# Semaphore waits pruned in the evacuation, FFN and attention stages, with the hidden-buffer counter rebased by one

A Trainium2 kernel in raw Bass, reviewed for correctness before it was run.

## The reference

~~~python
import jax, jax.numpy as jnp
from jax import lax
import numpy as np
D_MODEL = 2048
BATCH = 1
SEQ = 256
DEPTH = 2
N_MIXERS = 2
EPS = 1e-6
CHUNK = 128
GMLP_WIDTH = D_MODEL
GMLP_GROUP = 128
GMLP_GROUPS = GMLP_WIDTH // GMLP_GROUP
HEAD_DIM = 128
HEADS_PER_GROUP = D_MODEL // 256
DILATION_CONFIGS = ((128, 1), (512, 4), (2048, 16))
N_DIL = len(DILATION_CONFIGS)
ATTN_WIDTH = HEADS_PER_GROUP * HEAD_DIM
QKV_WIDTH = 3 * N_DIL * ATTN_WIDTH
ROT_DIM = HEAD_DIM // 4
ROPE_THETA = 500000.0
FFN_DIM = 5632
CONV_WIDTH = 3
kernel_name = "hybrid_gmlp_dilated_attn_convffn"
def rms_norm(x, g):
    xf = x.astype(jnp.float32)
    y = xf * lax.rsqrt(jnp.mean(xf * xf, axis=-1, keepdims=True) + EPS)
    return (y * g.astype(jnp.float32)).astype(x.dtype)
def layer_norm(x, g, b):
    xf = x.astype(jnp.float32)
    mu = jnp.mean(xf, axis=-1, keepdims=True)
    xc = xf - mu
    var = jnp.mean(xc * xc, axis=-1, keepdims=True)
    y = xc * lax.rsqrt(var + EPS) * g.astype(jnp.float32) + b.astype(jnp.float32)
    return y.astype(x.dtype)
def rotary_tables(seq):
    pos = jnp.arange(seq, dtype=jnp.float32)
    inv = jnp.float32(ROPE_THETA) ** (-jnp.arange(0, ROT_DIM, 2, dtype=jnp.float32) / ROT_DIM)
    ang = pos[:, None] * inv[None, :]
    return jnp.cos(ang), jnp.sin(ang)
def apply_partial_rope(t, cos, sin):
    half = ROT_DIM // 2
    c = cos[None, :, None, None, :].astype(t.dtype)
    s = sin[None, :, None, None, :].astype(t.dtype)
    t1 = t[..., :half]
    t2 = t[..., half:ROT_DIM]
    return jnp.concatenate([t1 * c - t2 * s, t1 * s + t2 * c, t[..., ROT_DIM:]], axis=-1)
def gmlp_chunk_mixer(h, w_in, ln_g, ln_b, w_s, b_s, w_out):
    B, S, _ = h.shape
    z = jax.nn.gelu(h @ w_in)
    u, v = jnp.split(z, 2, axis=-1)
    v = layer_norm(v, ln_g, ln_b)
    vc = v.reshape(B, S // CHUNK, CHUNK, GMLP_GROUPS, GMLP_GROUP)
    causal = jnp.tril(jnp.ones((CHUNK, CHUNK), dtype=bool))
    ws = jnp.where(causal[None], w_s, 0).astype(v.dtype)
    mixed = jnp.einsum('gts,bnsgc->bntgc', ws, vc) + b_s.T[None, None, :, :, None].astype(v.dtype)
    return (u * mixed.reshape(B, S, GMLP_WIDTH)) @ w_out
def dilated_group_attention(q, k, v, window, dilation):
    B, S, H, E = q.shape
    d = dilation
    wb = window // dilation
    L = S // d
    nb = -(-L // wb)
    Lp = nb * wb
    pad_end = ((0, 0), (0, Lp - L), (0, 0), (0, 0), (0, 0))
    pad_front = ((0, 0), (wb, 0), (0, 0), (0, 0), (0, 0))
    def strided(t):
        return jnp.pad(t.reshape(B, L, d, H, E), pad_end)
    def context(t):
        tp = jnp.pad(t, pad_front).reshape(B, nb + 1, wb, d, H, E)
        return jnp.concatenate([tp[:, :-1], tp[:, 1:]], axis=2)
    qb = strided(q).reshape(B, nb, wb, d, H, E)
    kc = context(strided(k))
    vc = context(strided(v))
    s = jnp.einsum('bnqrhe,bnkrhe->bnrhqk', qb, kc).astype(jnp.float32) * (HEAD_DIM ** -0.5)
    qi = jnp.arange(wb)[:, None]
    kj = jnp.arange(2 * wb)[None, :]
    dist = wb + qi - kj
    band = (dist >= 0) & (dist <= wb)
    key_sub = jnp.arange(nb)[:, None] * wb - wb + jnp.arange(2 * wb)[None, :]
    mask = band[None] & (key_sub >= 0)[:, None, :]
    s = jnp.where(mask[None, :, None, None], s, -jnp.inf)
    m = jnp.max(s, axis=-1, keepdims=True)
    p = jnp.exp(s - m)
    den = jnp.sum(p, axis=-1, keepdims=True)
    lse = (m + jnp.log(den))[..., 0]
    o = jnp.einsum('bnrhqk,bnkrhe->bnqrhe', p / den, vc.astype(jnp.float32))
    o = o.reshape(B, Lp, d, H, E)[:, :L].reshape(B, S, H, E)
    lse = jnp.transpose(lse, (0, 1, 4, 2, 3)).reshape(B, Lp, d, H)[:, :L].reshape(B, S, H)
    return o, lse
def dilated_attention_mixer(h, w_qkv, w_o, cos, sin):
    B, S, _ = h.shape
    qkv = (h @ w_qkv).reshape(B, S, 3, N_DIL, HEADS_PER_GROUP, HEAD_DIM)
    q = apply_partial_rope(qkv[:, :, 0], cos, sin)
    k = apply_partial_rope(qkv[:, :, 1], cos, sin)
    v = qkv[:, :, 2]
    outs, lses = [], []
    for g, (window, dilation) in enumerate(DILATION_CONFIGS):
        o_g, l_g = dilated_group_attention(q[:, :, g], k[:, :, g], v[:, :, g], window, dilation)
        outs.append(o_g)
        lses.append(l_g)
    wts = jax.nn.softmax(jnp.stack(lses), axis=0)
    o = jnp.einsum('gbsh,gbshe->bshe', wts, jnp.stack(outs))
    return o.reshape(B, S, ATTN_WIDTH).astype(h.dtype) @ w_o
def conv_ffn(h, w_gate, w_up, conv_w, conv_b, w_down):
    g = h @ w_gate
    g = lax.conv_general_dilated(
        g, conv_w[:, None, :].astype(g.dtype), window_strides=(1,),
        padding=[(CONV_WIDTH - 1, 0)], dimension_numbers=('NWC', 'WIO', 'NWC'),
        feature_group_count=FFN_DIM) + conv_b.astype(g.dtype)
    return (jax.nn.silu(g) * (h @ w_up)) @ w_down
def setup_inputs(seed: int = 0) -> dict:
    key = jax.random.key(seed)
    ks = jax.random.split(key, 24)
    n_a = (DEPTH + 1) // 2
    n_b = DEPTH // 2
    f32 = jnp.float32
    def dense(k, shape, fan_in):
        return jax.random.normal(k, shape, f32) * (fan_in ** -0.5)
    def gain(k, shape):
        return 1.0 + 0.02 * jax.random.normal(k, shape, f32)
    return {
        "x": jax.random.normal(ks[0], (BATCH, SEQ, D_MODEL), f32),
        "a_ln": gain(ks[1], (n_a, D_MODEL)),
        "a_w_in": dense(ks[2], (n_a, D_MODEL, 2 * GMLP_WIDTH), D_MODEL),
        "a_sgu_ln_g": gain(ks[3], (n_a, GMLP_WIDTH)),
        "a_sgu_ln_b": 0.02 * jax.random.normal(ks[4], (n_a, GMLP_WIDTH), f32),
        "a_w_s": dense(ks[5], (n_a, GMLP_GROUPS, CHUNK, CHUNK), CHUNK),
        "a_b_s": gain(ks[6], (n_a, GMLP_GROUPS, CHUNK)),
        "a_w_out": dense(ks[7], (n_a, GMLP_WIDTH, D_MODEL), GMLP_WIDTH),
        "b_ln": gain(ks[8], (n_b, D_MODEL)),
        "b_w_qkv": dense(ks[9], (n_b, D_MODEL, QKV_WIDTH), D_MODEL),
        "b_w_o": dense(ks[10], (n_b, ATTN_WIDTH, D_MODEL), ATTN_WIDTH),
        "ffn_ln": gain(ks[11], (DEPTH, D_MODEL)),
        "ffn_w_gate": dense(ks[12], (DEPTH, D_MODEL, FFN_DIM), D_MODEL),
        "ffn_w_up": dense(ks[13], (DEPTH, D_MODEL, FFN_DIM), D_MODEL),
        "ffn_conv_w": dense(ks[14], (DEPTH, CONV_WIDTH, FFN_DIM), CONV_WIDTH),
        "ffn_conv_b": 0.02 * jax.random.normal(ks[15], (DEPTH, FFN_DIM), f32),
        "ffn_w_down": dense(ks[16], (DEPTH, FFN_DIM, D_MODEL), FFN_DIM),
        "final_ln": gain(ks[17], (D_MODEL,)),
    }
def reference(x, a_ln, a_w_in, a_sgu_ln_g, a_sgu_ln_b, a_w_s, a_b_s, a_w_out,
              b_ln, b_w_qkv, b_w_o, ffn_ln, ffn_w_gate, ffn_w_up, ffn_conv_w,
              ffn_conv_b, ffn_w_down, final_ln):
    cos, sin = rotary_tables(x.shape[1])
    h = x
    for i in range(DEPTH):
        j = i // N_MIXERS
        if i % N_MIXERS == 0:
            h = h + gmlp_chunk_mixer(rms_norm(h, a_ln[j]), a_w_in[j], a_sgu_ln_g[j],
                                     a_sgu_ln_b[j], a_w_s[j], a_b_s[j], a_w_out[j])
        else:
            h = h + dilated_attention_mixer(rms_norm(h, b_ln[j]), b_w_qkv[j], b_w_o[j], cos, sin)
        h = h + conv_ffn(rms_norm(h, ffn_ln[i]), ffn_w_gate[i], ffn_w_up[i],
                         ffn_conv_w[i], ffn_conv_b[i], ffn_w_down[i])
    return rms_norm(h, final_ln)
_drawn_inputs = setup_inputs
def setup_inputs(seed=0):
    import zlib
    import numpy as np
    out = dict(_drawn_inputs(seed))
    spreads = {}
    factors = {'a_ln': 3.035,
     'a_sgu_ln_g': 7.091,
     'a_sgu_ln_b': 6.998,
     'a_b_s': 4.583,
     'b_ln': 8.0,
     'ffn_ln': 3.277,
     'ffn_conv_b': 4.669,
     'final_ln': 2.82}
    for name, (base, spread) in spreads.items():
        noise = np.random.default_rng([zlib.crc32(name.encode()), seed]).standard_normal(out[name].shape)
        drawn = base * np.exp(spread * noise) if base else spread * noise
        out[name] = __import__('jax').numpy.asarray(drawn.astype(out[name].dtype))
    for name, factor in factors.items():
        out[name] = (out[name] * factor).astype(out[name].dtype)
    return out
~~~

## The kernel before

This version passed the check below.

Parts that the change does not touch are left out, as marked.

~~~python
from contextlib import ExitStack
import numpy as np
import concourse.bass as bass
from concourse import mybir
F32 = mybir.dt.float32
F32R = mybir.dt.float32r
ACT = mybir.ActivationFunctionType
ALU = mybir.AluOpType
AX_X = mybir.AxisListType.X
P = 128
S = 256
D = 2048
KT = D // P
FFN = 5632
FB = FFN // P
HEADS = 8
GROUPS = 3
E = 128
CHUNK = 128
EPS = 1e-6
ROT = E // 4
HALF = ROT // 2
THETA = 500000.0
DILATIONS = ((128, 1), (512, 4), (2048, 16))
MASKED = -1e30
UT = 8
RING = 4
AHEAD = 2
UC = UT * P
U_V = 0
U_U = U_V + KT * KT // UT
U_AO = U_U + KT * KT // UT
U_F0 = U_AO + KT * KT // UT
U_D0 = U_F0 + 2 * FB * KT // UT
U_QKV = U_D0 + KT * FB // UT
HEAD_UNITS = 3 * GROUPS * KT // UT
U_WO = U_QKV + HEADS * HEAD_UNITS
U_F1 = U_WO + KT * HEADS // UT
U_D1 = U_F1 + 2 * FB * KT // UT
UNITS = U_D1 + KT * FB // UT
P_V = 0
P_U = P_V + KT // 2
P_AO = P_U + KT // 2
P_F0 = P_AO + KT // 2
P_D0 = P_F0 + FB
P_WO = P_D0 + KT // 2
P_F1 = P_WO + KT // 2
P_D1 = P_F1 + FB
C_ALN, C_SG, C_SB, C_BLN = 0, KT, 2 * KT, 3 * KT
C_FLN = 4 * KT
C_FIN = 6 * KT
C_CONV = 7 * KT
VECS = C_CONV + 2 * 4 * FB
GAINS = {0: C_ALN, 1: C_FLN, 2: C_BLN, 3: C_FLN + KT}
NORM_PAIRS = KT // 2
# ... lines 56 to 65 left out
SC = Q0 + GROUPS * S
def trunk(nc, w_stream, x_t, vecs_d, ws_t, bs_row, mask_d, rope_d, out_t):
    with ExitStack() as ctx:
        def sb(name, shape, dt=F32):
            return ctx.enter_context(nc.sbuf_tensor(name, shape, dt))
        def sem(name):
            return ctx.enter_context(nc.semaphore(name))
# ... lines 73 to 77 left out
        X = sb("X", [P, KT, 2 * S], F32R)
# ... lines 79 to 89 left out
        act_g = sb("act_g", [P, S])
        hidden = sb("hidden", [P, S])
        ident = sb("ident", [P, P])
        arena_at = nc.sbuf_base
        arena_bytes = FB * 2 * S * 4
        sb("arena", [P, FB * 2 * S])
        def place(name, at, shape, dt=F32):
            assert at + int(np.prod(shape[1:])) * 4 <= arena_bytes
            return nc.alloc_sbuf_tensor_at(name, shape, dt, offset=arena_at + at)
        hid = place("hid", 0, [P, FB, 2 * S], F32R)
        BLK = S * 4
        V = place("V", 0, [P, KT, S])
        U = place("U", KT * BLK, [P, KT, S])
        GX = place("GX", 2 * KT * BLK, [P, KT, 2 * S], F32R)
        at = 4 * KT * BLK
        WS = place("WS", at, [P, KT, P])
        BS = place("BS", at + 8 * BLK, [P, KT, P])
# ... lines 107 to 111 left out
        OX = place("OX", 0, [P, HEADS, 2 * S], F32R)
        at = HEADS * 2 * BLK
        QK = [place(f"QK{i}", at + i * 6 * BLK, [P, GROUPS, 2, S]) for i in range(2)]
        at += 12 * BLK
        VT = [place(f"VT{i}", at + i * 3 * BLK, [P, GROUPS, 2, P]) for i in range(2)]
# ... lines 117 to 128 left out
        Y = nc.alloc_sbuf_tensor_at("Y", [P, KT, S], F32, offset=x_at)
        acc = [ctx.enter_context(nc.psum_tensor(f"acc{i}", [P, 2, 2 * S], F32)) for i in range(2)]
        sc_ps = ctx.enter_context(nc.psum_tensor("sc_ps", [P, 3, 512], F32))
        sc_flat = sc_ps[:, :, :].rearrange("p b c -> p (b c)")
        misc = ctx.enter_context(nc.psum_tensor("misc", [P, 512], F32))
# ... lines 134 to 151 left out
        hcopied = sem("hcopied")
        pair_summed = sem("pair_summed")
        pair_taken = sem("pair_taken")
        x_hi = sem("x_hi")
        x_ready = sem("x_ready")
# ... lines 157 to 161 left out
        rinv_ready = sem("rinv_ready")
        gelued = sem("gelued")
        v_added = sem("v_added")
        mean_ready = sem("mean_ready")
# ... lines 166 to 183 left out
        tap0 = sem("tap0")
        silued = sem("silued")
        hid_made = sem("hid_made")
        hid_hi = sem("hid_hi")
        hid_ready = sem("hid_ready")
        qk_hcopied = sem("qk_hcopied")
        qk_summed = sem("qk_summed")
# ... lines 191 to 200 left out
        vh_ready = sem("vh_ready")
        scored = sem("scored")
        masked = sem("masked")
        maxed = sem("maxed")
        exped = sem("exped")
        rsum_inv = sem("rsum_inv")
        normed = sem("normed")
        p_turned = sem("p_turned")
        pt_ready = sem("pt_ready")
        attended = sem("attended")
        o_hi = sem("o_hi")
        o_ready = sem("o_ready")
        y_ready = sem("y_ready")
        y_done = sem("y_done")
# ... lines 215 to 234 left out
        def _(pool):
# ... lines 236 to 267 left out
            for p in range(KT // 2):
                pool.wait_ge(gelued, p + 1)
                if p:
                    pool.wait_ge(v_added, p)
# ... lines 272 to 283 left out
            for j in range(KT // 2):
                pool.wait_ge(gelued, P_U + j + 1)
                pool.wait_ge(mix_ready, 2 * j + 2)
                nc.gpsimd.tensor_tensor(U[:, 2 * j:2 * j + 2, :], U[:, 2 * j:2 * j + 2, :],
                                        V[:, 2 * j:2 * j + 2, :], ALU.mult).then_inc(gated, 1)
            norm_sums(1, KT // 2)
            norm_sums(2, KT // 2)
            pool.wait_ge(units_done, U_QKV)
            pool.dma_start(rope[:, :, :], rope_d).then_inc(rope_landed, 16)
            pool.dma_start(mask[:, :], mask_d).then_inc(mask_landed, 16)
            nc.gpsimd.memset(swap[:, :, :], 0.0).then_inc(swap_clear, 1)
            norm_sums(3, KT // 2)
            norm_sums(4, KT // 2)
        @block.scalar
        def _(act):
            def split_step(first, s, rounds=0):
                c = first + s + AHEAD
                slot, q = c % RING, rounds + c // RING
                act.wait_ge(raw_landed[slot], 16 * q + 16)
                wait_pos(act, units_done, RING * rounds + (c + 1 - RING))
                nc.scalar.activation(w_hi[slot][:, :], raw[slot][:, :], ACT.Copy).then_inc(hi_ready, 1)
            def settled():
                act.wait_ge(vecs_landed, 16)
            def high_copy(pair, s, done):
                act.wait_ge(units_done, done)
                wait_pos(act, pair_summed, pair)
                nc.scalar.activation(hc[:, :, :], acc[s][:, :, 0:S], ACT.Copy).then_inc(hcopied, 1)
            def square_pair(n, pr):
                nc.scalar.activation(sq[:, :, :], h[:, pair_of(pr), :], ACT.Square).then_inc(squared, 1)
            def norm_pair(n, pr):
                wait_pos(act, ss_added, NORM_PAIRS * n + pr)
                settled()
                for b in range(2):
                    nc.scalar.activation(X[:, 2 * pr + b, 0:S], h[:, 2 * pr + b, :], ACT.Copy,
                                         scale=vecs[:, one(GAINS[n] + 2 * pr + b)]).then_inc(x_hi, 1)
                square_pair(n, pr)
            def rms(n):
                act.wait_ge(ms_ready, n + 1)
                nc.scalar.activation(std[:, :], misc[:, 0:S], ACT.Sqrt, bias=eps[:, :]).then_inc(rms_ready, 1)
            def gelu_evac(pair, pr, stage, s, dst, done):
                if stage == 0:
                    high_copy(pair, s, done)
                if stage == 1:
                    act.wait_ge(pair_taken, pair + 1)
                    settled()
                    nc.scalar.activation(dst[:, pair_of(pr), :], gu[:, :, 2:S + 2], ACT.Gelu_apprx_tanh)\
                        .then_inc(gelued, 1)
            def residual(n, pair, pr, stage, s, done):
                if stage == 0:
                    high_copy(pair, s, done)
                if stage == 1:
                    act.wait_ge(pair_taken, pair + 1)
                    if n < 4:
                        norm_pair(n, pr)
                    else:
                        act.wait_ge(ss_added, NORM_PAIRS * n + pr)
                        for b in range(2):
                            nc.scalar.activation(Y[:, 2 * pr + b, :], h[:, 2 * pr + b, :], ACT.Copy,
                                                 scale=vecs[:, one(C_FIN + 2 * pr + b)]).then_inc(y_ready, 1)
                        square_pair(n, pr)
            def ffn_evac(layer, pair, j, stage, s, done):
                f = FB * layer + j
                cv = C_CONV + 4 * FB * layer
                if stage == 0:
                    high_copy(pair, s, done)
                if stage == 1:
                    act.wait_ge(pair_taken, pair + 1)
                    wait_pos(act, silued, f)
                    settled()
                    nc.scalar.activation(conv[:, :], gu[:, 0, 2:S + 2], ACT.Identity,
                                         bias=vecs[:, one(cv + 3 * FB + j)],
                                         scale=vecs[:, one(cv + 2 * FB + j)]).then_inc(tap2, 1)
                if stage == 2:
                    act.wait_ge(tap0, f + 1)
                    wait_pos(act, hid_made, f)
                    nc.scalar.activation(act_g[:, :], conv[:, :], ACT.Silu).then_inc(silued, 1)
                if stage == 3:
                    act.wait_ge(hid_made, f + 1)
                    settled()
                    nc.scalar.activation(hid[:, j, 0:S], hidden[:, :], ACT.Copy).then_inc(hid_hi, 1)
            def ffn(layer, u0, p0, ud, pd):
                rms(1 + 2 * layer)
                with act.Fori(0, FB // 2) as i:
                    for s in range(4, 12):
                        c = s // 4 - 1
                        split_step(u0, s, rounds=2 * i)
                        ffn_evac(layer, p0 + 2 * i + c, 2 * i + c, s % 4, c, u0 + 8 * i + 4 * (c + 1))
                def down(i, s, split):
                    c = s // 11 - 1
                    if split:
                        split_step(ud, s, rounds=11 * i)
                    if c >= 0 and s % 11 < 2:
                        residual(2 + 2 * layer, pd + 4 * i + c, 4 * i + c, s % 11, c % 2, ud + 44 * i + 11 * (c + 1))
                if layer == 0:
                    with act.Fori(0, 2) as i:
                        for s in range(4, 48):
# ... lines 380 to 402 left out
            with act.Fori(0, KT // 4) as i:
                for s in range(4, 12):
                    c = s // 4 - 1
                    split_step(U_V, s, rounds=2 * i)
                    gelu_evac(P_V + 2 * i + c, 2 * i + c, s % 4, c, V, U_V + 8 * i + 4 * (c + 1))
            for k in range(4, KT * KT // UT + 4):
                split_step(U_U, k)
                j = k // 4 - 1
                if j == 6 and k % 4 == 1:
                    act.wait_ge(ln_added, 8)
                gelu_evac(P_U + j, j, k % 4, j % 2, U, U_U + 4 * (j + 1))
                if 5 <= k < 9:
                    c = k - 5
# ... lines 416 to 440 left out
                    act.wait_ge(units_done, U_QKV + HEAD_UNITS * h_ + 6 * g + 4)
                    wait_pos(act, vh_summed, gi)
                    nc.scalar.activation(hc[:, :, :], acc[0][:, :, 0:S], ACT.Copy).then_inc(qk_hcopied, 1)
                if stage == 1:
                    act.wait_ge(qk_taken, gi + 1)
                    act.wait_ge(swap_clear, 1)
                    wait_pos(act, roped, gi)
                    nc.scalar.activation(swap[0:HALF, :, :], QK[par][2 * HALF:3 * HALF, g, :, :], ACT.Copy)\
                        .then_inc(swapped, 1)
                    nc.scalar.activation(swap[2 * HALF:3 * HALF, :, :], QK[par][0:HALF, g, :, :], ACT.Copy)\
                        .then_inc(swapped, 1)
            def v_evac(h_, g):
                gi = GROUPS * h_ + g
                act.wait_ge(units_done, U_QKV + HEAD_UNITS * h_ + 6 * g + 6)
                act.wait_ge(qk_summed, gi + 1)
                nc.scalar.activation(hc[:, 0, :], acc[1][:, 0, 0:S], ACT.Copy).then_inc(vh_hcopied, 1)
            def v_turn(h_, g, par):
                gi = GROUPS * h_ + g
                act.wait_ge(vh_turned, gi + 1)
                if g == 0:
                    wait_pos(act, attended, h_ - 1)
                nc.scalar.activation(VT[par][:, g, :, :].rearrange("p a b -> p (a b)"), misc[:, S:2 * S], ACT.Copy)\
                    .then_inc(vh_ready, 1)
            def softmax_exp(h_):
                for t, (a, b, _) in enumerate(score_parts):
                    act.wait_ge(maxed, 2 * h_ + t + 1)
                    nc.scalar.activation(sm[:, a:b], sm[:, a:b], ACT.Exp, bias=nmax[:, t:t + 1],
                                         accum_out=rsum[:, t:t + 1]).then_inc(exped, 1)
            def p_turn(h_):
                act.wait_ge(p_turned, h_ + 1)
                wait_pos(act, attended, h_)
                for a, b, c in score_parts:
                    nc.scalar.activation(pt[:, a:b], sc_flat[:, c:c + b - a], ACT.Copy).then_inc(pt_ready, 1)
            def head_out(h_):
                act.wait_ge(attended, h_ + 1)
                settled()
                nc.scalar.activation(OX[:, h_, 0:S], acc[1][:, 1, 0:S], ACT.Copy).then_inc(o_hi, 1)
            def head_step(h_, par, t, before, rounds=0, c0=0):
                split_step(U_QKV + c0, t, rounds=rounds)
                if before and t == 0:
                    v_evac(h_ - 1, 2)
                if before and t == 2:
                    v_turn(h_ - 1, 2, 1 - par)
                if before and t == 3:
                    softmax_exp(h_ - 1)
                if t % 6 == 0 and t:
                    v_evac(h_, t // 6 - 1)
                if t % 6 == 2 and t > 2:
                    v_turn(h_, t // 6 - 1, par)
                if t % 6 >= 4:
# ... lines 491 to 512 left out
            with act.Fori(0, 4) as i:
                for s in range(2, 6):
                    c = s // 2 - 1
                    split_step(U_WO, s, rounds=i)
                    residual(3, P_WO + 2 * i + c, 2 * i + c, s % 2, c, U_WO + 4 * i + 2 * (c + 1))
            for s in range(2, 4):
                split_step(U_F1, s)
            ffn(1, U_F1, P_F1, U_D1, P_D1)
            rms(4)
        @block.vector
        def _(dve):
            def split_step(first, s, rounds=0):
                c = first + s + AHEAD
                slot = c % RING
                dve.wait_ge(hi_ready, RING * rounds + c + 1)
                nc.vector.tensor_tensor(w_lo[slot][:, :], raw[slot][:, :], w_hi[slot][:, :], ALU.subtract)\
                    .then_inc(lo_ready, 1)
            def sum_pair(pair, s):
                dve.wait_ge(hcopied, pair + 1)
                wait_pos(dve, pair_taken, pair)
                nc.vector.tensor_tensor(tsum[:, :, :], hc[:, :, :], acc[s][:, :, S:2 * S], ALU.add)\
                    .then_inc(pair_summed, 1)
            def inverse_rms(n):
                dve.wait_ge(rms_ready, n + 1)
                nc.vector.reciprocal(rinv[:, :], std[:, :]).then_inc(rinv_ready, 1)
                dve.wait_ge(rinv_ready, n + 1)
            def x_low(n, pr):
                for b in range(2):
                    dve.wait_ge(x_hi, KT * n + 2 * pr + b + 1)
                    nc.vector.scalar_tensor_tensor(X[:, 2 * pr + b, S:2 * S], h[:, 2 * pr + b, :],
                                                   vecs[:, one(GAINS[n] + 2 * pr + b)], X[:, 2 * pr + b, 0:S],
                                                   ALU.mult, ALU.subtract).then_inc(x_ready, 1)
            def scale_pair(pair, s, in_use, uses):
                sum_pair(pair, s)
                dve.wait_ge(pair_summed, pair + 1)
                wait_pos(dve, in_use, uses)
                nc.vector.tensor_tensor(gu[:, :, 2:S + 2], tsum[:, :, :], over(rinv, 2), ALU.mult)\
                    .then_inc(pair_taken, 1)
            def residual(n, pair, pr, stage, s):
                if stage == 0:
                    sum_pair(pair, s)
                    dve.wait_ge(pair_summed, pair + 1)
                    nc.vector.tensor_tensor(h[:, pair_of(pr), :], h[:, pair_of(pr), :], tsum[:, :, :], ALU.add)\
                        .then_inc(pair_taken, 1)
                if stage == 1 and n < 4:
                    x_low(n, pr)
            def ffn_evac(layer, pair, j, stage, s):
                f = FB * layer + j
                cv = C_CONV + 4 * FB * layer
                if stage == 0:
                    scale_pair(pair, s, hid_made, f)
                if stage == 1:
                    dve.wait_ge(tap2, f + 1)
                    nc.vector.scalar_tensor_tensor(conv[:, :], gu[:, 0, 1:S + 1], vecs[:, one(cv + FB + j)], conv[:, :],
                                                   ALU.mult, ALU.add).then_inc(tap1, 1)
                    dve.wait_ge(tap1, f + 1)
                    nc.vector.scalar_tensor_tensor(conv[:, :], gu[:, 0, 0:S], vecs[:, one(cv + j)], conv[:, :],
                                                   ALU.mult, ALU.add).then_inc(tap0, 1)
                if stage == 2:
                    dve.wait_ge(silued, f + 1)
                    wait_pos(dve, hid_ready, f)
                    nc.vector.tensor_tensor(hidden[:, :], act_g[:, :], gu[:, 1, 2:S + 2], ALU.mult)\
                        .then_inc(hid_made, 1)
                if stage == 3:
                    dve.wait_ge(hid_hi, f + 1)
                    nc.vector.tensor_tensor(hid[:, j, S:2 * S], hidden[:, :], hid[:, j, 0:S], ALU.subtract)\
                        .then_inc(hid_ready, 1)
            def ffn(layer, u0, p0, ud, pd):
                inverse_rms(1 + 2 * layer)
                with dve.Fori(0, FB // 2) as i:
                    for s in range(4, 12):
                        c = s // 4 - 1
                        split_step(u0, s, rounds=2 * i)
                        ffn_evac(layer, p0 + 2 * i + c, 2 * i + c, s % 4, c)
                def down(i, s, split):
                    c = s // 11 - 1
                    if split:
                        split_step(ud, s, rounds=11 * i)
                    if c >= 0 and s % 11 < 2:
                        residual(2 + 2 * layer, pd + 4 * i + c, 4 * i + c, s % 11, c % 2)
                if layer == 0:
                    with dve.Fori(0, 2) as i:
                        for s in range(4, 48):
                            down(i, s, True)
                else:
                    for i in range(2):
                        for s in range(4, 48):
                            down(i, s, ud + 44 * i + s + AHEAD < UNITS)
            dve.wait_ge(vecs_landed, 16)
            for pr in range(NORM_PAIRS):
                x_low(0, pr)
                if pr == 1:
                    split_step(U_V, -2)
                if pr == 5:
                    split_step(U_V, -1)
            for s in range(4):
                split_step(U_V, s)
            inverse_rms(0)
            with dve.Fori(0, KT // 4) as i:
                for s in range(4, 12):
                    c = s // 4 - 1
                    split_step(U_V, s, rounds=2 * i)
                    if s % 4 == 0:
                        scale_pair(P_V + 2 * i + c, c, gelued, P_V + 2 * i + c)
            for k in range(4, KT * KT // UT + 4):
                split_step(U_U, k)
                j = k // 4 - 1
                if k % 4 == 0:
                    scale_pair(P_U + j, j % 2, gelued, P_U + j)
                if 4 <= k < 8:
                    c = k - 4
                    dve.wait_ge(mean_ready, 1)
                    nc.vector.tensor_tensor(V[:, 4 * c:4 * c + 4, :], V[:, 4 * c:4 * c + 4, :],
                                            over(misc[:, 0:S], 4), ALU.subtract).then_inc(centered, 1)
                if k == 11:
                    dve.wait_ge(ln_std, 1)
                    nc.vector.reciprocal(ln_rinv[:, :], std[:, :]).then_inc(ln_rinv_ready, 1)
                    dve.wait_ge(ln_rinv_ready, 1)
                g = k - 12
                if 0 <= g < KT:
                    wait_pos(dve, vn_turned, g - 1)
                    nc.vector.scalar_tensor_tensor(vn[g % 2][:, :], V[:, g, :], vec(C_SG + g), ln_rinv[:, :],
                                                   ALU.mult, ALU.mult).then_inc(vn_scaled, 1)
                    dve.wait_ge(vn_scaled, g + 1)
                    nc.vector.tensor_scalar(vn[g % 2][:, :], vn[g % 2][:, :], vec(C_SB + g), None, ALU.add)\
                        .then_inc(vn_ready, 1)
                g = k - 16
                if 0 <= g < KT:
                    dve.wait_ge(mixed, g + 1)
                    if g == 0:
                        dve.wait_ge(bs_landed, 16)
                    nc.vector.tensor_tensor(V[:, g, :].rearrange("p (n t) -> p n t", n=2),
                                            mix_ps[g % 2].rearrange("p (n t) -> p n t", n=2),
                                            BS[:, g, None, :].broadcast_to([P, 2, P]), ALU.add).then_inc(mix_ready, 1)
                for jg in range(NORM_PAIRS):
                    if k == gx_step(jg):
                        dve.wait_ge(gx_hi, jg + 1)
                        nc.vector.tensor_tensor(GX[:, pair_of(jg), S:2 * S], U[:, pair_of(jg), :],
                                                GX[:, pair_of(jg), 0:S], ALU.subtract).then_inc(gx_ready, 1)
            with dve.Fori(0, KT // 4) as i:
                for s in range(4, 12):
                    c = s // 4 - 1
                    split_step(U_AO, s, rounds=2 * i)
                    residual(1, P_AO + 2 * i + c, 2 * i + c, s % 4, c)
            ffn(0, U_F0, P_F0, U_D0, P_D0)
            def qk_evac(h_, g, stage, par):
                gi = GROUPS * h_ + g
                if stage == 0:
                    dve.wait_ge(qk_hcopied, gi + 1)
                    wait_pos(dve, vh_taken, gi)
                    nc.vector.tensor_tensor(tsum[:, :, :], hc[:, :, :], acc[0][:, :, S:2 * S], ALU.add)\
                        .then_inc(qk_summed, 1)
                    dve.wait_ge(qk_summed, gi + 1)
                    if g == 0:
                        wait_pos(dve, scored, h_ - 1)
                    nc.vector.tensor_tensor(QK[par][:, g, :, :], tsum[:, :, :], over(rinv, 2), ALU.mult)\
                        .then_inc(qk_taken, 1)
                if stage == 1:
                    rows = 3 * HALF
                    dve.wait_ge(rope_landed, 16)
                    dve.wait_ge(swapped, 2 * gi + 2)
                    nc.vector.tensor_tensor(swap[0:rows, :, :], swap[0:rows, :, :],
                                            rope[0:rows, 1, None, :].broadcast_to([rows, 2, S]), ALU.mult)\
                        .then_inc(rope_sin, 1)
                    nc.vector.tensor_tensor(QK[par][0:rows, g, :, :], QK[par][0:rows, g, :, :],
                                            rope[0:rows, 0, None, :].broadcast_to([rows, 2, S]), ALU.mult)\
                        .then_inc(rope_cos, 1)
                    dve.wait_ge(rope_sin, gi + 1)
                    dve.wait_ge(rope_cos, gi + 1)
                    nc.vector.tensor_tensor(QK[par][0:rows, g, :, :], QK[par][0:rows, g, :, :], swap[0:rows, :, :],
                                            ALU.add).then_inc(roped, 1)
            def v_evac(h_, g):
                gi = GROUPS * h_ + g
                dve.wait_ge(vh_hcopied, gi + 1)
                dve.wait_ge(qk_taken, gi + 1)
                nc.vector.tensor_tensor(tsum[:, 0, :], hc[:, 0, :], acc[1][:, 0, S:2 * S], ALU.add)\
                    .then_inc(vh_summed, 1)
                dve.wait_ge(vh_summed, gi + 1)
                wait_pos(dve, vh_turned, gi)
                nc.vector.tensor_tensor(vrow[:, :], tsum[:, 0, :], rinv[:, :], ALU.mult).then_inc(vh_taken, 1)
            def mask_scores(h_):
                dve.wait_ge(mask_landed, 16)
                dve.wait_ge(scored, h_ + 1)
                wait_pos(dve, p_turned, h_)
                for a, b, c in score_parts:
                    nc.vector.scalar_tensor_tensor(sm[:, a:b], sc_flat[:, c:c + b - a], float(E) ** -0.5, mask[:, a:b],
                                                   ALU.mult, ALU.add).then_inc(masked, 1)
                for t, (a, b, _) in enumerate(score_parts):
                    dve.wait_ge(masked, 2 * h_ + t + 1)
                    nc.vector.reduce_max(nmax[:, t:t + 1], sm[:, a:b], AX_X, negate=True).then_inc(maxed, 1)
            def normalize(h_):
                dve.wait_ge(exped, 2 * h_ + 2)
                nc.vector.reciprocal(rrec[:, :], rsum[:, :]).then_inc(rsum_inv, 1)
                dve.wait_ge(rsum_inv, h_ + 1)
                for t, (a, b, _) in enumerate(score_parts):
                    nc.vector.tensor_scalar(sm[:, a:b], sm[:, a:b], rrec[:, t:t + 1], None, ALU.mult)\
                        .then_inc(normed, 1)
            def head_out(h_):
                dve.wait_ge(o_hi, h_ + 1)
                nc.vector.tensor_tensor(OX[:, h_, S:2 * S], acc[1][:, 1, 0:S], OX[:, h_, 0:S], ALU.subtract)\
                    .then_inc(o_ready, 1)
            def head_step(h_, par, t, before, rounds=0, c0=0):
                split_step(U_QKV + c0, t, rounds=rounds)
# ... lines 716 to 753 left out
            for c in range(4):
                nc.vector.tensor_tensor(Y[:, 4 * c:4 * c + 4, :], Y[:, 4 * c:4 * c + 4, :], over(rinv, 4), ALU.mult)\
                    .then_inc(y_done, 1)
        @block.tensor
        def _(pe):
# ... lines 759 to 772 left out
            def tiles_of(pair_set, moving, k_tiles, n):
                at = [n * UT + t for t in range(UT)]
                return [(acc[pair_set][:, a // k_tiles, :], moving, a % k_tiles, a % k_tiles == 0,
                         a % k_tiles == k_tiles - 1) for a in at]
            def two_pairs(u, pair, moving, k_tiles, needs=None, after=None):
                per = 2 * k_tiles // UT
                for n in range(2 * per):
                    if n % per == 0:
                        wait_pos(pe, pair_summed, pair + n // per - 1)
                    multiply(u + n, n % RING, tiles_of(n // per, moving, k_tiles, n % per),
                             needs if n < k_tiles // UT else None)
                    if after:
                        after(n)
            def mean_square(n):
                pe.wait_ge(ss_added, NORM_PAIRS * (n + 1))
                for b in range(2):
                    op = nc.tensor.matmul(misc[:, 0:S], mean_w[:, :], ssum[:, b * S:(b + 1) * S],
                                          start=(b == 0), stop=(b == 1))
                op.then_inc(ms_ready, 1)
            def normed_ready(n):
                return lambda kt: pe.wait_ge(x_ready, KT * n + kt + 1)
            def product(u0, p0, pairs, moving, k_tiles, needs, n=None):
                two_pairs(u0, p0, moving, k_tiles, needs, (lambda k: mean_square(n) if k == 2 else None)
                          if n is not None else None)
                per = 4 * k_tiles // UT
                with pe.Fori(1, pairs // 2) as i:
                    two_pairs(u0 + per * i, p0 + 2 * i, moving, k_tiles)
            def down(layer, ud, pd):
                with pe.Fori(0, 2) as i:
                    pe.wait_ge(hid_ready, FB * (layer + 1) - 1)
                    for c in range(4):
                        wait_pos(pe, pair_summed, pd + 4 * i + c - 1)
                        for n in range(11):
                            def needs(kt, c=c, n=n):
                                if c == 0 and n < 6 and kt == FB - 1:
                                    pe.wait_ge(hid_ready, FB * (layer + 1))
                            multiply(ud + 44 * i + 11 * c + n, (11 * c + n) % RING, tiles_of(c % 2, hid, FB, n), needs)
            pe.wait_ge(cleared, 5)
            pe.wait_ge(ident_set, 1)
            product(U_V, P_V, KT // 2, X, KT, normed_ready(0), 0)
            for k in range(KT * KT // UT):
                if k % 4 == 0:
                    pe.wait_ge(pair_summed, P_U + k // 4 - 1)
                multiply(U_U + k, k % RING, tiles_of(k // 4 % 2, X, KT, k % 4))
                if k == 2:
                    pe.wait_ge(v_added, KT // 2)
                    for b in range(2):
                        op = nc.tensor.matmul(misc[:, 0:S], mean_w[:, :], vsum[:, b, :], start=(b == 0), stop=(b == 1))
                    op.then_inc(mean_ready, 1)
                if k == 9:
                    pe.wait_ge(ln_added, 8)
                    for b in range(2):
                        op = nc.tensor.matmul(misc[:, S:2 * S], mean_w[:, :], vsum[:, b, :], start=(b == 0), stop=(b == 1))
                    op.then_inc(var_ready, 1)
                g = k - 15
# ... lines 828 to 839 left out
                    for n in range(2):
                        op = nc.tensor.transpose(turn_ps[g % 2][:, P * n:P * (n + 1)],
                                                 vn[g % 2][:, P * n:P * (n + 1)], ident[:, :])
                    op.then_inc(vn_turned, 1)
            def gx_needed(kt):
                if kt % 2 == 0:
                    pe.wait_ge(gx_ready, kt // 2 + 1)
            product(U_AO, P_AO, KT // 2, GX, KT, gx_needed)
            product(U_F0, P_F0, FB, X, KT, normed_ready(1), 1)
            down(0, U_D0, P_D0)
            def v_turn(h_, g):
                gi = GROUPS * h_ + g
                pe.wait_ge(vh_taken, gi + 1)
                wait_pos(pe, vh_ready, gi)
                for n in range(2):
                    op = nc.tensor.transpose(misc[:, S + P * n:S + P * (n + 1)], vrow[:, P * n:P * (n + 1)], ident[:, :])
                op.then_inc(vh_turned, 1)
            def scores(h_, par):
                pe.wait_ge(roped, GROUPS * (h_ + 1))
                wait_pos(pe, pt_ready, 2 * h_)
                for g in range(GROUPS):
                    q, k = QK[par][:, g, 0, :], QK[par][:, g, 1, :]
                    nc.tensor.matmul(sc_flat[:, P * g:P * (g + 1)], q[:, 0:P], k[:, 0:P], start=True, stop=True)
                    op = nc.tensor.matmul(sc_flat[:, Q1 + S * g:Q1 + S * (g + 1)], q[:, P:S], k, start=True, stop=True)
                op.then_inc(scored, 1)
            def p_turn(h_):
                pe.wait_ge(normed, 2 * h_ + 2)
                for a, b, c in score_parts:
                    for n in range((b - a) // P):
                        op = nc.tensor.transpose(sc_flat[:, c + P * n:c + P * (n + 1)], sm[:, a + P * n:a + P * (n + 1)],
                                                 ident[:, :])
                op.then_inc(p_turned, 1)
            def attend(h_, par):
                pe.wait_ge(pt_ready, 2 * h_ + 2)
                pe.wait_ge(vh_ready, GROUPS * (h_ + 1))
                wait_pos(pe, o_ready, h_)
                for g in range(GROUPS):
                    nc.tensor.matmul(acc[1][:, 1, 0:P], VT[par][:, g, 0, :], pt[:, P * g:P * (g + 1)],
                                     start=(g == 0), stop=(g == GROUPS - 1))
                for g in range(GROUPS):
                    for n in range(2):
                        c = Q0 + S * g + P * n
                        op = nc.tensor.matmul(acc[1][:, 1, P:S], VT[par][:, g, n, :], pt[:, c:c + P],
                                              start=(g == 0 and n == 0), stop=(g == GROUPS - 1 and n == 1))
                op.then_inc(attended, 1)
            def head(h_, par, before, u, needs=None, first=False):
                for t in range(HEAD_UNITS):
                    g, b = t // 6, t % 6 // 2
                    gi = GROUPS * h_ + g
                    if t % 6 == 0:
                        wait_pos(pe, qk_summed, gi)
                    if t % 6 == 4:
                        wait_pos(pe, vh_summed, gi)
                    bank = acc[0][:, b, :] if b < 2 else acc[1][:, 0, :]
                    kts = [(t % 2) * UT + n for n in range(UT)]
# ... lines 895 to 907 left out
                    if before and t == 12:
                        attend(h_ - 1, 1 - par)
            pe.wait_ge(pair_summed, P_WO)
            head(0, 0, False, U_QKV, normed_ready(2), first=True)
            with pe.Fori(0, 3) as i:
# ... lines 913 to 920 left out
            pe.wait_ge(vh_summed, GROUPS * HEADS)
            pe.wait_ge(o_ready, HEADS)
            product(U_WO, P_WO, KT // 2, OX, HEADS, None)
            product(U_F1, P_F1, FB, X, KT, normed_ready(3), 3)
            down(1, U_D1, P_D1)
            mean_square(4)
# ... lines 927 to 961 left out
def kernel(x, a_ln, a_w_in, a_sgu_ln_g, a_sgu_ln_b, a_w_s, a_b_s, a_w_out, b_ln, b_w_qkv, b_w_o,
# ... lines 963 to 965 left out
    f = np.asarray
    conv = [columns(v) for layer in range(2) for v in (*f(ffn_conv_w)[layer], f(ffn_conv_b)[layer])]
    arrays = {
        "w_stream": stream(f(a_w_in)[0], f(a_w_out)[0], f(b_w_qkv)[0], f(b_w_o)[0],
# ... lines 970 to 980 left out
    args = [nc.dram_tensor(name, a.shape, F32, kind="ExternalInput").ap() for name, a in arrays.items()]
    out_t = nc.dram_tensor("out_t", (P, KT, S), F32, kind="ExternalOutput").ap()
# ... lines 983 to 987 left out
~~~

## The change

The change drops waits whose ordering is already carried by other semaphores, many of which asked for the value zero on the first trip of a dynamic loop. It touches the pair evacuation (`hc`, `tsum`, `gu`), the FFN activation chain and the per-head attention hand-offs. The reuse guard on `hidden` is kept, but `hid_ready` now starts at one through an initial `memset` of `hidden`. Its waiters on the Vector engine and TensorE are raised by one to match.

~~~diff
--- before.py
+++ after.py
@@ -305,9 +305,8 @@
             def settled():
                 act.wait_ge(vecs_landed, 16)
             def high_copy(pair, s, done):
                 act.wait_ge(units_done, done)
-                wait_pos(act, pair_summed, pair)
                 nc.scalar.activation(hc[:, :, :], acc[s][:, :, 0:S], ACT.Copy).then_inc(hcopied, 1)
             def square_pair(n, pr):
                 nc.scalar.activation(sq[:, :, :], h[:, pair_of(pr), :], ACT.Square).then_inc(squared, 1)
             def norm_pair(n, pr):
@@ -347,16 +346,14 @@
                 if stage == 0:
                     high_copy(pair, s, done)
                 if stage == 1:
                     act.wait_ge(pair_taken, pair + 1)
-                    wait_pos(act, silued, f)
                     settled()
                     nc.scalar.activation(conv[:, :], gu[:, 0, 2:S + 2], ACT.Identity,
                                          bias=vecs[:, one(cv + 3 * FB + j)],
                                          scale=vecs[:, one(cv + 2 * FB + j)]).then_inc(tap2, 1)
                 if stage == 2:
                     act.wait_ge(tap0, f + 1)
-                    wait_pos(act, hid_made, f)
                     nc.scalar.activation(act_g[:, :], conv[:, :], ACT.Silu).then_inc(silued, 1)
                 if stage == 3:
                     act.wait_ge(hid_made, f + 1)
                     settled()
@@ -456,10 +453,8 @@
                 nc.scalar.activation(hc[:, 0, :], acc[1][:, 0, 0:S], ACT.Copy).then_inc(vh_hcopied, 1)
             def v_turn(h_, g, par):
                 gi = GROUPS * h_ + g
                 act.wait_ge(vh_turned, gi + 1)
-                if g == 0:
-                    wait_pos(act, attended, h_ - 1)
                 nc.scalar.activation(VT[par][:, g, :, :].rearrange("p a b -> p (a b)"), misc[:, S:2 * S], ACT.Copy)\
                     .then_inc(vh_ready, 1)
             def softmax_exp(h_):
                 for t, (a, b, _) in enumerate(score_parts):
@@ -467,9 +462,8 @@
                     nc.scalar.activation(sm[:, a:b], sm[:, a:b], ACT.Exp, bias=nmax[:, t:t + 1],
                                          accum_out=rsum[:, t:t + 1]).then_inc(exped, 1)
             def p_turn(h_):
                 act.wait_ge(p_turned, h_ + 1)
-                wait_pos(act, attended, h_)
                 for a, b, c in score_parts:
                     nc.scalar.activation(pt[:, a:b], sc_flat[:, c:c + b - a], ACT.Copy).then_inc(pt_ready, 1)
             def head_out(h_):
                 act.wait_ge(attended, h_ + 1)
@@ -528,9 +522,8 @@
                 nc.vector.tensor_tensor(w_lo[slot][:, :], raw[slot][:, :], w_hi[slot][:, :], ALU.subtract)\
                     .then_inc(lo_ready, 1)
             def sum_pair(pair, s):
                 dve.wait_ge(hcopied, pair + 1)
-                wait_pos(dve, pair_taken, pair)
                 nc.vector.tensor_tensor(tsum[:, :, :], hc[:, :, :], acc[s][:, :, S:2 * S], ALU.add)\
                     .then_inc(pair_summed, 1)
             def inverse_rms(n):
                 dve.wait_ge(rms_ready, n + 1)
@@ -541,12 +534,11 @@
                     dve.wait_ge(x_hi, KT * n + 2 * pr + b + 1)
                     nc.vector.scalar_tensor_tensor(X[:, 2 * pr + b, S:2 * S], h[:, 2 * pr + b, :],
                                                    vecs[:, one(GAINS[n] + 2 * pr + b)], X[:, 2 * pr + b, 0:S],
                                                    ALU.mult, ALU.subtract).then_inc(x_ready, 1)
-            def scale_pair(pair, s, in_use, uses):
+            def scale_pair(pair, s):
                 sum_pair(pair, s)
                 dve.wait_ge(pair_summed, pair + 1)
-                wait_pos(dve, in_use, uses)
                 nc.vector.tensor_tensor(gu[:, :, 2:S + 2], tsum[:, :, :], over(rinv, 2), ALU.mult)\
                     .then_inc(pair_taken, 1)
             def residual(n, pair, pr, stage, s):
                 if stage == 0:
@@ -559,9 +551,9 @@
             def ffn_evac(layer, pair, j, stage, s):
                 f = FB * layer + j
                 cv = C_CONV + 4 * FB * layer
                 if stage == 0:
-                    scale_pair(pair, s, hid_made, f)
+                    scale_pair(pair, s)
                 if stage == 1:
                     dve.wait_ge(tap2, f + 1)
                     nc.vector.scalar_tensor_tensor(conv[:, :], gu[:, 0, 1:S + 1], vecs[:, one(cv + FB + j)], conv[:, :],
                                                    ALU.mult, ALU.add).then_inc(tap1, 1)
@@ -569,9 +561,9 @@
                     nc.vector.scalar_tensor_tensor(conv[:, :], gu[:, 0, 0:S], vecs[:, one(cv + j)], conv[:, :],
                                                    ALU.mult, ALU.add).then_inc(tap0, 1)
                 if stage == 2:
                     dve.wait_ge(silued, f + 1)
-                    wait_pos(dve, hid_ready, f)
+                    dve.wait_ge(hid_ready, f + 1)
                     nc.vector.tensor_tensor(hidden[:, :], act_g[:, :], gu[:, 1, 2:S + 2], ALU.mult)\
                         .then_inc(hid_made, 1)
                 if stage == 3:
                     dve.wait_ge(hid_hi, f + 1)
@@ -597,8 +589,9 @@
                 else:
                     for i in range(2):
                         for s in range(4, 48):
                             down(i, s, ud + 44 * i + s + AHEAD < UNITS)
+            nc.vector.memset(hidden[:, :], 0.0).then_inc(hid_ready, 1)
             dve.wait_ge(vecs_landed, 16)
             for pr in range(NORM_PAIRS):
                 x_low(0, pr)
                 if pr == 1:
@@ -612,14 +605,14 @@
                 for s in range(4, 12):
                     c = s // 4 - 1
                     split_step(U_V, s, rounds=2 * i)
                     if s % 4 == 0:
-                        scale_pair(P_V + 2 * i + c, c, gelued, P_V + 2 * i + c)
+                        scale_pair(P_V + 2 * i + c, c)
             for k in range(4, KT * KT // UT + 4):
                 split_step(U_U, k)
                 j = k // 4 - 1
                 if k % 4 == 0:
-                    scale_pair(P_U + j, j % 2, gelued, P_U + j)
+                    scale_pair(P_U + j, j % 2)
                 if 4 <= k < 8:
                     c = k - 4
                     dve.wait_ge(mean_ready, 1)
                     nc.vector.tensor_tensor(V[:, 4 * c:4 * c + 4, :], V[:, 4 * c:4 * c + 4, :],
@@ -662,10 +655,8 @@
                     wait_pos(dve, vh_taken, gi)
                     nc.vector.tensor_tensor(tsum[:, :, :], hc[:, :, :], acc[0][:, :, S:2 * S], ALU.add)\
                         .then_inc(qk_summed, 1)
                     dve.wait_ge(qk_summed, gi + 1)
-                    if g == 0:
-                        wait_pos(dve, scored, h_ - 1)
                     nc.vector.tensor_tensor(QK[par][:, g, :, :], tsum[:, :, :], over(rinv, 2), ALU.mult)\
                         .then_inc(qk_taken, 1)
                 if stage == 1:
                     rows = 3 * HALF
@@ -692,9 +683,8 @@
                 nc.vector.tensor_tensor(vrow[:, :], tsum[:, 0, :], rinv[:, :], ALU.mult).then_inc(vh_taken, 1)
             def mask_scores(h_):
                 dve.wait_ge(mask_landed, 16)
                 dve.wait_ge(scored, h_ + 1)
-                wait_pos(dve, p_turned, h_)
                 for a, b, c in score_parts:
                     nc.vector.scalar_tensor_tensor(sm[:, a:b], sc_flat[:, c:c + b - a], float(E) ** -0.5, mask[:, a:b],
                                                    ALU.mult, ALU.add).then_inc(masked, 1)
                 for t, (a, b, _) in enumerate(score_parts):
@@ -798,15 +788,15 @@
                 with pe.Fori(1, pairs // 2) as i:
                     two_pairs(u0 + per * i, p0 + 2 * i, moving, k_tiles)
             def down(layer, ud, pd):
                 with pe.Fori(0, 2) as i:
-                    pe.wait_ge(hid_ready, FB * (layer + 1) - 1)
+                    pe.wait_ge(hid_ready, FB * (layer + 1))
                     for c in range(4):
                         wait_pos(pe, pair_summed, pd + 4 * i + c - 1)
                         for n in range(11):
                             def needs(kt, c=c, n=n):
                                 if c == 0 and n < 6 and kt == FB - 1:
-                                    pe.wait_ge(hid_ready, FB * (layer + 1))
+                                    pe.wait_ge(hid_ready, FB * (layer + 1) + 1)
                             multiply(ud + 44 * i + 11 * c + n, (11 * c + n) % RING, tiles_of(c % 2, hid, FB, n), needs)
             pe.wait_ge(cleared, 5)
             pe.wait_ge(ident_set, 1)
             product(U_V, P_V, KT // 2, X, KT, normed_ready(0), 0)
@@ -855,9 +845,8 @@
                     op = nc.tensor.transpose(misc[:, S + P * n:S + P * (n + 1)], vrow[:, P * n:P * (n + 1)], ident[:, :])
                 op.then_inc(vh_turned, 1)
             def scores(h_, par):
                 pe.wait_ge(roped, GROUPS * (h_ + 1))
-                wait_pos(pe, pt_ready, 2 * h_)
                 for g in range(GROUPS):
                     q, k = QK[par][:, g, 0, :], QK[par][:, g, 1, :]
                     nc.tensor.matmul(sc_flat[:, P * g:P * (g + 1)], q[:, 0:P], k[:, 0:P], start=True, stop=True)
                     op = nc.tensor.matmul(sc_flat[:, Q1 + S * g:Q1 + S * (g + 1)], q[:, P:S], k, start=True, stop=True)
@@ -871,9 +860,8 @@
                 op.then_inc(p_turned, 1)
             def attend(h_, par):
                 pe.wait_ge(pt_ready, 2 * h_ + 2)
                 pe.wait_ge(vh_ready, GROUPS * (h_ + 1))
-                wait_pos(pe, o_ready, h_)
                 for g in range(GROUPS):
                     nc.tensor.matmul(acc[1][:, 1, 0:P], VT[par][:, g, 0, :], pt[:, P * g:P * (g + 1)],
                                      start=(g == 0), stop=(g == GROUPS - 1))
                 for g in range(GROUPS):
~~~

## The check

The check is the build for the chip, then a run in the instruction-level simulator with its race detector on. The run must end, and the outputs must be finite and agree with the reference within bounds. The ways it can end:

A. it passes
B. a data race: two accesses to the same memory (SBUF, PSUM or DRAM) that nothing orders, a PSUM bank conflict among them
C. a semaphore race: a wait that different increments can meet, or an increment or clear that is not ordered with a wait and can change what the wait sees
D. deadlock or hang: instructions wait on each other for ever, whether the build finds the cycle, the simulator stops, or the run times out
E. NaN or inf turns up in an output or on the way
F. wrong values: finite, but they differ from the reference by more than the check allows
G. a read of memory that was never written or still holds another tile's data, or an access out of bounds
H. the build refuses the kernel: no space, an operand or instruction that the hardware rules do not allow, or a check of the builder such as low-precision accumulation
I. the chip stops the program with an error

## The review, before the run

Only ordering changes, so each removed wait needs another path from the old access to the new one.

**`hc` (Scalar writes, Vector reads).** `high_copy` loses `pair_summed >= pair`. Every evacuator runs stage 1 of the previous pair first, with `act.wait_ge(pair_taken, pair + 1)`. Vector issues that increment only after its own `pair_summed` wait. At P_WO, TensorE waited for `vh_summed` 24 before the units that ACT waits for. Safe.

**`tsum` (Vector only).** `sum_pair` loses `pair_taken >= pair`. It still waits for `hcopied >= pair + 1`, and ACT makes that copy only after waiting for `pair_taken >= pair`. Safe.

**`conv`, `act_g`.** Stage 3 of block f-1 waits for `hid_made >= f` before stages 1 and 2 of block f. Vector makes `hid_made` after waiting on `silued`, so both removed waits are covered, across the layer boundary too.

**`gu` in the FFN.** `hcopied` for block f follows ACT's stage 3 wait for `hid_made >= f`. That covers the gate taps and the read of `gu[:, 1, ...]`. Safe.

**`gu` in the gelu phases.** This is one of the two weaker places. ACT's gelu of pair p-1 increments only `gelued`, which Vector no longer waits for. The remaining order is that the gelu precedes `high_copy(p)` in ACT's queue, and Vector waits for `hcopied >= p + 1`. This needs ACT to finish in order.

The accepted code already depends on such order. Two back-to-back `x_hi` increments are told apart by count in `x_low`. TensorE signals only the last of several matmuls or transposes.

**`acc[1][:, 1, :]` (attend against `head_out`).** `attend(h)` loses `o_ready >= h`. ACT's read is covered because Vector waits for `o_hi`. Vector's own read precedes `normalize(h)` in its queue, and that increments `normed`. TensorE waits for `normed >= 2h+2` in `p_turn(h)` before `attend(h)`. The bank has no overlapping readers and writer, provided Vector also finishes in order.

**`sc_ps`, `sm`, `pt`.**
- `scores(h)` loses `pt_ready >= 2h`. `attend(h-1)` waited for `pt_ready >= 2(h-1)+2 = 2h` earlier on TensorE.
- `mask_scores(h)` loses `p_turned >= h`. The `scored` it waits for comes after that `attend`, and ACT's copies came after `p_turned >= h`.
- `p_turn(h)` on ACT loses `attended >= h`. `head_out(h-1)` waited for exactly `attended >= h` one head earlier.

**`VT`, `QK` (two buffers each).** `v_turn(h, 0)` needs `attended >= h-1`, which `head_out(h-2)` waits for during head h-1. `qk_evac(h, 0)` needs `scored >= h-1`, which `mask_scores(h-2)` waits for. TensorE attends head h-1 at step 12 of 18 in head h. The elided step code must place `head_out` after that and within the same head, because `head_step` handles only h and h-1.

**`hid_ready` counts.**
- The memset gives 1, and finishing block f gives f+2.
- Stage 2 of block f waits for f+1, meaning block f-1 is done. At f=0 it waits for the memset, which orders the two writes of `hidden`.
- At f=44, the first block of layer 1, it waits for 45 = 1 + 44.
- `down` now waits for 44 and 88, which are 43 and 87 finished blocks as before.
- The late wait asks for 45 and 89, which are 44 and 88 finished blocks.
- Only Vector increments the semaphore, so no foreign increment can meet a wait.

**Other points.** Removed waits cannot add a deadlock, and the rebased waits ask for the same events. All shown `scale_pair` callers use the new signature. `hidden` is a separate fp32 SBUF tensor outside the arena, so the memset is legal and overlaps nothing. No arithmetic changes. An elided reader of `hid_ready` would be one count early, but none is visible.

The Trainium skill's VectorE page warns that queue order alone does not protect a same-engine read-after-write. The weak places here are different: a cross-engine wait on a later completion from an in-order queue.

Least trust: the gelu reuse of `gu`, then `attend` without `o_ready`. Both become races only if the detector rejects in-order completion on ACT or Vector.

A 84%, B 10%, C 2%, D 1%, E 0.5%, F 1%, G 0.5%, H 0.5%, I 0.5%.

Forecast: A

## The result

The version passed the check.

## Which parts matter

Each of these was run through the same check:

- the change without its part at lines 309 to 358 (from `wait_pos(act, pair_summed, pair)`) of the kernel before: passed the check
- the change without its part at lines 666 to 802 (from `if g == 0:`) of the kernel before: passed the check
- the change without its part at lines 808 to 875 (from `pe.wait_ge(hid_ready, FB * (layer + 1))`) of the kernel before: failed with a data race ("RaceCondition: Single-core race (core 0) / READ(hid_49) without proper synchronization with prior op WRITE(hid_49) which is Activation instruction #580, but this READ is only synchronized with Activation instructions through #579. / Prior Instruction I-1014 : ACT Activation out=[dt.float32r@hid_49_set:R[Activation_tmp_1012][[22528, 128], [1, 256]]] in=[dt.float32@hidden_set:[[256, 128], [1, 256]], 0, 1, 0] func=ActivationFunctionType.Copy  update:S[hid_hi]++1")

## Why

The change deletes waits and raises the `hid_ready` count by one. It holds because the order that each deleted wait gave is carried by other waits, in places together with an engine's queue order, and because the late reader of `hid` was raised with the count.

**`hid_ready`.** Only Vector increments it. `nc.vector.memset(hidden[:, :], 0.0).then_inc(hid_ready, 1)` makes it 1, so finishing block f makes it f+2. Stage 2 of block f waits for f+1: the memset at f=0, block f-1 after that.

TensorE's late wait, `pe.wait_ge(hid_ready, FB * (layer + 1) + 1)`, asks for 45 and 89. Those values mean 44 and 88 finished blocks.

The part starting at line 808 is this late wait, together with the `pt_ready` and `o_ready` deletions. Without it the late wait is 44, which now means 43 finished blocks, and nothing asks for block 43. That run failed with a race between a read of `hid` and ACT's `hid_hi` copy. The message does not name the reader, but Vector's own read of `hid` waits for `hid_hi`, which leaves TensorE. The two waits which that run kept can only add order, so the unraised number is the cause.

The code shows why the gap is one instruction wide:
- Block 43 is trip i=21, c=1, so its stage 3 falls in step s=11.
- In that step ACT first runs `split_step` for unit u0 + 168 + 13 = u0 + 181. F0 has 176 units, so this is unit U_D0 + 5. ACT then makes the `hid` copy.
- `down` reads kt 43 at c=0, n=5, which is also unit U_D0 + 5.
- Waiting for that unit's weights reaches ACT's split copy and stops just short of the `hid` copy. This matches #580 against #579. Whether `multiply` waits for `lo_ready` is in lines left out.

**The early wait.** Line 802 belongs to the part from 666 to 802. Without that part the early wait stays at 43 and means 42 finished blocks, yet the run passed. Block 42 finishes at s=7 of the last trip, and its first read is also in unit U_D0 + 5, whose weights Vector splits at s=11. The weight stream would therefore cover it, again if `multiply` waits for `lo_ready`.

**`hc`, `tsum`, `conv`, `act_g`.** ACT's stage 1 waits for `pair_taken >= pair + 1` before the next `high_copy`. ACT's stage 3 waits for `hid_made >= f + 1` before the next block's `conv` and `act_g`. Restoring the three ACT waits of lines 309 to 358 also passed. The full version passed without them, so the detector needs none of them.

**`gu` in the gelu phases.** No wait on `gelued` remains in `scale_pair`. The order is ACT's own queue: the gelu of pair p-1, then `high_copy(p)`, whose `hcopied` Vector waits for. The pass shows that the detector accepts a later completion on ACT as covering the earlier read. Moving the gelu after the next `high_copy` would break this (not run).

**Attention.** `scores(h)` follows `attend(h-1)` on TensorE, which waited for `pt_ready >= 2h`. `attend(h)` without `o_ready` is covered if Vector's `head_out(h-1)` comes before `normalize(h)`, because `p_turn(h)` waits for `normed >= 2h + 2`. That placement is in lines left out, and so are the steps behind the two-buffer reuse of `VT` and `QK`. The full run passed.

**The memset.** Without it, Vector's stage 2 of block 0 would wait for `hid_ready >= 1`. The first increment would then come from stage 3 of block 0, later in Vector's own queue, so the kernel would hang (not run).

The evidence tests no deletion on its own. It also does not say whether the early wait is needed at all.

## On a chip

The pass accepts chains in which a later completion on ACT or Vector stands for an earlier access of the same engine, as with `gu` and `attend`. The Trainium skill's TensorE page calls the ACT and DVE queues strict FIFO, while its VectorE page measures stale same-engine read-after-write when no semaphore is waited on. Whether these particular chains always hold on silicon is shown by no run here.

## The review in hindsight

The forecast was right. The deciding step was the `hid_ready` count: "The late wait asks for 45 and 89, which are 44 and 88 finished blocks." The run with the late wait left at its old number failed with a race on `hid`, so this was the number that had to be right.

The review put least trust in `gu` and in `attend` without `o_ready`. The full version passed with both, and no run isolates either.

One gap is how the `attend` argument is stated. "Vector's own read precedes `normalize(h)` in its queue" is given as fact, though the step order that decides it is not printed. The review marked the limit on where `head_out` falls under `VT` and `QK`, but not here.

It rightly recounted both TensorE waits. The printed unit arithmetic suggests that the early one is already covered by the weight stream, and the run without the 666 to 802 part passed with it one count low.

## What to carry to other kernels

When a semaphore gets an extra initial increment, list every waiter and recompute in finished work what each number now means. Here the late TensorE wait left at its old number raced on the last block. A run that passes with one wait too low does not prove that the number is right, because another stream may happen to cover it. Before deleting a wait, write out the chain that replaces it and note which links rest only on an engine's queue order.
